# A change to a kernel

A Trainium2 kernel in Tile. Each change is traced through the code before it is run; then its result is given, and at the end why.

## The inputs

From the reference program:

~~~python
D_MODEL = 1024
BATCH = 1
SEQ = 512
DEPTH = 2
DEC_BATCH = 8
DEC_SEQ = 16
PAST_LEN = 128
CHUNK = 64
N_MIXERS = 2
N_A = (DEPTH + 1) // 2
N_B = DEPTH // 2
EPS = 1e-5
EXPAND = 2
D_INNER = EXPAND * D_MODEL
SSM_HEAD_DIM = 64
SSM_HEADS = D_INNER // SSM_HEAD_DIM
SSM_STATE = 128
SSM_GROUPS = 8
HEADS_PER_GROUP = SSM_HEADS // SSM_GROUPS
GN = SSM_GROUPS * SSM_STATE
CONV_WIDTH = 4
CONV_DIM = D_INNER + 2 * GN
SSD_CHUNK = CHUNK
A_PROJ = D_INNER + CONV_DIM + SSM_HEADS
NORM_GROUP = D_INNER // SSM_GROUPS
G_WIDTH = EXPAND * D_MODEL
G_CHUNK = 128
G_GROUPS = 8
G_GROUP_DIM = G_WIDTH // G_GROUPS
B_PROJ = 3 * G_WIDTH
kernel_name = 'hybrid_ssd_gmlp_streaming_step'
_drawn_inputs = setup_inputs
def setup_inputs(seed: int = 0) -> dict:
    key = jax.random.key(seed)
    ks = jax.random.split(key, 20)
    f32 = jnp.float32
    def nrm(k, shape, scale):
        return scale * jax.random.normal(k, shape, f32)
    x_prompt = nrm(ks[0], (BATCH, SEQ, D_MODEL), 1.0)
    x_sample = nrm(ks[1], (DEC_BATCH, DEC_SEQ, D_MODEL), 1.0)
    cache_conv = nrm(ks[2], (N_A, DEC_BATCH, CONV_WIDTH - 1, CONV_DIM), 1.0)
    state_ssm = nrm(ks[3], (N_A, DEC_BATCH, SSM_HEADS, SSM_HEAD_DIM, SSM_STATE), 0.1)
    norm_w = 1.0 + nrm(ks[4], (DEPTH, D_MODEL), 0.1)
    final_norm_w = 1.0 + nrm(ks[5], (D_MODEL,), 0.1)
    a_w_in = nrm(ks[6], (N_A, D_MODEL, A_PROJ), D_MODEL ** -0.5)
    a_conv_w = nrm(ks[7], (N_A, CONV_WIDTH, CONV_DIM), CONV_WIDTH ** -0.5)
    a_conv_b = nrm(ks[8], (N_A, CONV_DIM), 0.02)
    dt0 = jnp.exp(jax.random.uniform(ks[9], (N_A, SSM_HEADS), f32, math.log(1e-3), math.log(1e-1)))
    a_dt_bias = dt0 + jnp.log(-jnp.expm1(-dt0))
    a_log = jnp.log(jax.random.uniform(ks[10], (N_A, SSM_HEADS), f32, 1.0, 16.0))
    a_d = 1.0 + nrm(ks[11], (N_A, SSM_HEADS), 0.1)
    a_norm_w = 1.0 + nrm(ks[12], (N_A, D_INNER), 0.1)
    a_w_out = nrm(ks[13], (N_A, D_INNER, D_MODEL), D_INNER ** -0.5)
    b_w_in = nrm(ks[14], (N_B, D_MODEL, B_PROJ), D_MODEL ** -0.5)
    b_ln_w = 1.0 + nrm(ks[15], (N_B, G_WIDTH), 0.1)
    b_ln_b = nrm(ks[16], (N_B, G_WIDTH), 0.02)
    b_w_sp = nrm(ks[17], (N_B, G_GROUPS, G_CHUNK, G_CHUNK), G_CHUNK ** -0.5)
    b_b_sp = 1.0 + nrm(ks[18], (N_B, G_GROUPS, G_CHUNK), 0.1)
    b_w_out = nrm(ks[19], (N_B, G_WIDTH, D_MODEL), G_WIDTH ** -0.5)
    return {'x_prompt': x_prompt, 'x_sample': x_sample,
            'cache_conv': cache_conv, 'state_ssm': state_ssm,
            'norm_w': norm_w, 'final_norm_w': final_norm_w,
            'a_w_in': a_w_in, 'a_conv_w': a_conv_w, 'a_conv_b': a_conv_b,
            'a_dt_bias': a_dt_bias, 'a_log': a_log, 'a_d': a_d,
            'a_norm_w': a_norm_w, 'a_w_out': a_w_out,
            'b_w_in': b_w_in, 'b_ln_w': b_ln_w, 'b_ln_b': b_ln_b,
            'b_w_sp': b_w_sp, 'b_b_sp': b_b_sp, 'b_w_out': b_w_out}
def setup_inputs(seed=0):
    import zlib
    import numpy as np
    out = dict(_drawn_inputs(seed))
    spreads = {}
    factors = {'b_ln_b': 2.911}
    for name, (base, spread) in spreads.items():
        noise = np.random.default_rng([zlib.crc32(name.encode()), seed]).standard_normal(out[name].shape)
        drawn = base * np.exp(spread * noise) if base else spread * noise
        out[name] = __import__('jax').numpy.asarray(drawn.astype(out[name].dtype))
    for name, factor in factors.items():
        out[name] = (out[name] * factor).astype(out[name].dtype)
    return out
~~~

## The kernel

This version passes the check below.

~~~python
from collections import deque
from contextlib import ExitStack
import concourse.bass as bass
import concourse.tile as tile
from concourse import mybir
from concourse._compat import with_exitstack
F32 = mybir.dt.float32
F32R = mybir.dt.float32r
I32 = mybir.dt.int32
AF = mybir.ActivationFunctionType
ALU = mybir.AluOpType
PSUM = bass.MemoryType.PSUM
P = 128
D = 1024
NT = 640
TT = 5
KD = D // P
HEADS = 32
GROUPS = 8
EPS = 1e-5
STEP = (-2 ** (-13 / 27), 2 ** (-4 / 9), -2 ** (-1 / 3))
SEED = 0x5EF9B8AF - 2 ** 31
HALVES = ((0, 384), (384, 640))
_C = {}
_off = 0
for _n, _w in (("nw0", 8), ("ident", 128), ("dtb", 32), ("alog", 32), ("sel", 32), ("blk", 8),
               ("triP", 128), ("triS", 128), ("sufP", 128), ("sufS", 128),
               ("convw", 128), ("convb", 32), ("dskip", 16), ("anw", 16), ("lnw", 16), ("lnb", 16)):
    _C[_n] = (_off, _off + _w)
    _off += _w
NCST = _off
NCST1 = _C["triP"][0]
@with_exitstack
def hybrid_step(ctx: ExitStack, tc: tile.TileContext, xin, xT0, cst, wdt, cache, wA, wAo, h0in, wB, wBv, wBo,
                lnwb, spc, bsp, nwb, y_out, nconv_out, sspP_out, sspS_out, v_out):
    nc = tc.nc
    V, S, G, T = nc.vector, nc.scalar, nc.gpsimd, nc.tensor
    const = ctx.enter_context(tc.tile_pool(name="const", bufs=1))
    wpool = ctx.enter_context(tc.tile_pool(name="wpool", bufs=3))
    npool = ctx.enter_context(tc.tile_pool(name="npool", bufs=1))
    small = ctx.enter_context(tc.tile_pool(name="small", bufs=4))
    ps_in = ctx.enter_context(tc.tile_pool(name="ps_in", bufs=2, space=PSUM))
    ps_m = ctx.enter_context(tc.tile_pool(name="ps_m", bufs=2, space=PSUM))
    ps_y = ctx.enter_context(tc.tile_pool(name="ps_y", bufs=2, space=PSUM))
    ps_op = ctx.enter_context(tc.tile_pool(name="ps_op", bufs=2, space=PSUM))
    h1 = const.tile([P, TT, D], F32, name="h1")
    csb = const.tile([P, NCST], F32, name="csb")
    ones = const.tile([P, P], F32, name="ones")
    V.memset(ones, 1.0)
    S.activation(small.tile([P, 1], F32, name="pre"), ones[:, 0:1], AF.Exp)
    def C(n):
        a, b = _C[n]
        return csb[:, a:b]
    ident, triP, triS = C("ident"), C("triP"), C("triS")
    def mm(out, lhsT, rhs, start=True, stop=True):
        T.matmul(out, lhsT=lhsT, rhs=rhs, start=start, stop=stop)
    def rsqrt(src, eps, n, src2=None):
        x = small.tile([P, n], F32, name="rx", tag="rx")
        r = small.tile([P, n], F32, name="rr", tag="rr")
        t = small.tile([P, n], F32, name="rt", tag="rt")
        if src2 is None:
            V.tensor_scalar(x, src, eps, None, ALU.add)
        else:
            V.scalar_tensor_tensor(x, src, eps, src2, ALU.add, ALU.add)
        V.tensor_scalar(r.bitcast(I32), x.bitcast(I32), 1, None, ALU.logical_shift_right)
        V.tensor_scalar(r.bitcast(I32), r.bitcast(I32), -1.0, float(0x5F3759DF if n > 1 else SEED), ALU.mult, ALU.add)
        for k in range(3):
            if n > 1:
                V.tensor_tensor(out=t, in0=r, in1=r, op=ALU.mult)
                V.scalar_tensor_tensor(t, t, -0.5, x, ALU.mult, ALU.mult)
                V.scalar_tensor_tensor(r, t, 1.5, r, ALU.add, ALU.mult)
            else:
                V.scalar_tensor_tensor(t, r, r, x, ALU.mult, ALU.mult)
                V.scalar_tensor_tensor(r, t, -3 * STEP[k] ** 2, r, ALU.add, ALU.mult)
        return r
    def wsplit(eng, pool, src, scale=None):
        raw = (pool or wpool).tile([P, 1024], F32, name="raw", tag="raw", bufs=2)
        nc.sync.dma_start(out=raw, in_=src)
        H = wpool.tile([P, 1024], F32R, name="wh", tag="wh", bufs=4)
        L = wpool.tile([P, 1024], F32R, name="wl", tag="wl", bufs=4)
        if scale is None:
            S.copy(out=H, in_=raw)
            eng.tensor_tensor(out=L, in0=raw, in1=H.bitcast(F32), op=ALU.subtract)
        else:
            S.activation(H, raw, AF.Identity, scale=scale)
            V.scalar_tensor_tensor(L, raw, scale, H.bitcast(F32), ALU.mult, ALU.subtract)
        return H, L
    class Stream:
        def __init__(self, srcs, ahead):
            self.srcs, self.ahead, self.got, self.n, self.pools = srcs, ahead, [], 0, {}
        def fill(self, ahead):
            while len(self.got) < min(len(self.srcs), self.n + ahead):
                i = len(self.got)
                self.got.append(wsplit(G if i in on_pool else V, self.pools.get(i), *self.srcs[i]))
        def first(self, n, between):
            raw = wpool.tile([P, 1024], F32, name="raw", tag="raw", bufs=2)
            H = wpool.tile([P, 1024], F32R, name="wh", tag="wh", bufs=4)
            L = wpool.tile([P, 1024], F32R, name="wl", tag="wl", bufs=4)
            for i in range(n):
                sl = slice(i * 1024 // n, (i + 1) * 1024 // n)
                nc.sync.dma_start(out=raw[:, sl], in_=self.srcs[0][0][:, sl])
                between(i)
                S.copy(out=H[:, sl], in_=raw[:, sl])
                V.tensor_tensor(out=L[:, sl], in0=raw[:, sl], in1=H[:, sl].bitcast(F32), op=ALU.subtract)
            self.got.append(None)
            self.n = 1
            return H, L
        def next(self, ahead=None):
            self.fill(1 + (self.ahead if ahead is None else ahead))
            r = self.got[self.n]
            self.got[self.n] = None
            self.n += 1
            return r
    def norm_tiles():
        xH = npool.tile([P, KD, NT], F32R, name="xH", tag="xH")
        xL = npool.tile([P, KD, NT], F32R, name="xL", tag="xL")
        return xH, xL
    def norm_first(zp, rb):
        xH, xL = norm_tiles()
        xt = zp.tile([P, KD, NT], F32, name="xt")
        nc.sync.dma_start(out=csb[:, :8], in_=cst[:, :8])
        nc.sync.dma_start(out=xt[:, 0, :], in_=xT0[0])
        dw = zp.tile([P, KD, HEADS], F32, name="dw")
        nc.sync.dma_start(out=dw, in_=wdt)
        dHL = zp.tile([P, KD, 2, HEADS], F32R, name="dHL")
        S.copy(out=dHL[:, :, 0], in_=dw)
        V.tensor_tensor(out=dHL[:, :, 1], in0=dw, in1=dHL[:, :, 0].bitcast(F32), op=ALU.subtract)
        W = stream.first(2, lambda i: [nc.sync.dma_start(out=xt[:, k, :], in_=xT0[k]) for k in ((1,), range(2, KD))[i]])
        nc.sync.dma_start(out=csb[:, 8:NCST1], in_=cst[:, 8:NCST1])
        acc = [zp.tile([P, NT], F32, name=f"sqa{i}") for i in range(2)]
        for k in range(KD):
            w = C("nw0")[:, k:k + 1]
            S.activation(xH[:, k, :], xt[:, k, :], AF.Identity, scale=w)
            V.scalar_tensor_tensor(xL[:, k, :], xt[:, k, :], w, xH[:, k, :].bitcast(F32), ALU.mult, ALU.subtract)
        stream.fill(1)
        warm = ps_op.tile([P, 512], F32, name="warm", tag="op")
        for _ in range(13):
            mm(warm[:, :P], ones, ones)
        pdt, px0 = [[pool.tile([P, 512], F32, name="pin", tag=tag)[:, :b - a] for a, b in HALVES]
                    for pool, tag in ((ps_y, "y"), (ps_in, "in"))]
        def dt_step(k):
            lw = dHL[:, k].rearrange("p a h -> p (a h)")
            for (a, b), o in zip(HALVES, pdt):
                mm(o[:64], lw, xH[:, k, a:b], start=(k == 0), stop=False)
                mm(o[:64], lw, xL[:, k, a:b], start=False, stop=(k == KD - 1))
        dt_step(0)
        for k in range(KD):
            if k + 1 < KD:
                dt_step(k + 1)
            for h in range(2):
                in_proj_step(W, (xH, xL), px0[h], h, k)
        dtT = zp.tile([64, NT], F32, name="dtT")
        for (a, b), o in zip(HALVES, pdt):
            S.copy(out=dtT[:, a:b], in_=o[:64])
        for k in range(KD):
            if k < 2:
                S.activation(acc[k], xt[:, k, :], AF.Square, scale=1.0 / 32)
            else:
                S.activation(xt[:, k, :], xt[:, k, :], AF.Square, scale=1.0 / 32)
                (V if k % 2 else G).tensor_tensor(out=acc[k % 2], in0=acc[k % 2], in1=xt[:, k, :], op=ALU.add)
        V.tensor_tensor(out=acc[0], in0=acc[0], in1=acc[1], op=ALU.add)
        rs = small.tile([P, TT], F32, name="rs0")
        def fin():
            pms = ps_m.tile([P, TT], F32, name="pms", tag="m")
            for t in range(TT):
                mm(pms[:, t:t + 1], acc[0][:, t * P:(t + 1) * P], ones[:, 0:1])
            V.tensor_copy(rs, rsqrt(pms, EPS, TT))
            ptd = ps_m.tile([P, TT, HEADS], F32, name="ptd", tag="m")
            for t in range(TT):
                mm(ptd[:, t, :], dtT[:, t * P:(t + 1) * P], C("sel")[:64])
            return ptd
        def half(a, b):
            pb = ps_m.tile([P, 512], F32, name="pb", tag="m")
            for t in range(a // P, b // P):
                dg = zp.tile([P, P], F32, name="dg", tag="dg", bufs=2)
                V.tensor_scalar(dg, ident, rs[:, t:t + 1], None, ALU.mult)
                mm(pb[:, t * P - a:(t + 1) * P - a], ones, dg)
            S.copy(out=rb[:, a:b], in_=pb[:, :b - a])
        return (xH, xL), px0, rs, fin, half
    def norm_tile(t, zp, nwt):
        ss = small.tile([P, 1], F32, name="ss")
        xs = zp.tile([P, D], F32, name=f"xs{t}")
        S.activation(xs, h1[:, t, :], AF.Square, scale=1.0 / 32, accum_out=ss)
        rs = rsqrt(ss, EPS, 1)
        V.scalar_tensor_tensor(xs, h1[:, t, :], rs, nwt, ALU.mult, ALU.mult)
        return xs
    def norm_transpose(xHL, t, xs):
        xH, xL = xHL
        tsl = slice(t * P, (t + 1) * P)
        for kk in range(2):
            pt = ps_y.tile([P, 4, P], F32, name="pt", tag="y")
            for k in range(4):
                T.transpose(out=pt[:, k, :], in_=xs[:, (4 * kk + k) * P:(4 * kk + k + 1) * P], identity=ident)
            hv = xH[:, 4 * kk:4 * kk + 4, tsl]
            S.copy(out=hv, in_=pt)
            V.tensor_tensor(out=xL[:, 4 * kk:4 * kk + 4, tsl], in0=pt, in1=hv.bitcast(F32), op=ALU.subtract)
    def in_proj_step(W, xT, o, h, k):
        (wH, wL), (xH, xL) = W, xT
        a, b = HALVES[h]
        ks = slice(k * P, (k + 1) * P)
        mm(o, wH[:, ks], xH[:, k, a:b], start=(k == 0), stop=False)
        mm(o, wH[:, ks], xL[:, k, a:b], start=False, stop=False)
        mm(o, wL[:, ks], xH[:, k, a:b], start=False, stop=(k == KD - 1))
    def token_sums(sq):
        ps = ps_m.tile([P, NT // 4], F32, name="pss", tag="m")
        sv = sq.rearrange("p (t j c) -> p j t c", j=4, c=32)
        for j in range(4):
            mm(ps[32 * j:32 * j + 32].rearrange("p (t c) -> p t c", c=32), ones[:, 0:32], sv[:, j])
        tr = small.tile([P, NT // 4], F32, name="tr", tag="tr", bufs=1)
        V.transpose(out=tr, in_=ps)
        return tr.rearrange("p (t c) -> p t c", c=32)[:, :, 0]
    side = deque()
    def pump(n=1):
        for _ in range(min(n, len(side))):
            side.popleft()()
    def in_proj(W, xT, pool=None, tag="in", at=(1, 3, 5, 7, 9, 11, 13)):
        outs = []
        for h, (a, b) in enumerate(HALVES):
            o = (pool or ps_in).tile([P, 512], F32, name="pin", tag=tag)[:, :b - a]
            outs.append(o)
            for k in range(KD):
                in_proj_step(W, xT, o, h, k)
                if 8 * h + k in at:
                    pump()
        return outs
    def out_proj(Ws, ys, acc, pieces=range(2 * TT), banks="oyoyoyoyoy", after=None, at=(1, 3)):
        for p in pieces:
            t, dh = p // 2, p % 2
            tsl = slice(t * P, (t + 1) * P)
            dsl = slice(dh * 512, (dh + 1) * 512)
            ps = bank(banks[p], "pop")
            n = len(ys)
            for i in range(n):
                (wH, wL), (yH, yL) = Ws[i], ys[i]
                mm(ps, yH[:, tsl], wH[:, dsl], start=(i == 0), stop=False)
                mm(ps, yL[:, tsl], wH[:, dsl], start=False, stop=False)
                mm(ps, yH[:, tsl], wL[:, dsl], start=False, stop=(i == n - 1))
            acc(ps, t, dsl)
            if after is not None:
                after(t, dsl, dh)
            if p in at:
                pump()
    def bank(b, n):
        return {"o": ps_op, "y": ps_y, "m": ps_m}[b].tile([P, 512], F32, name=n, tag={"o": "op"}.get(b, b))
    def split(dst_pool, src, tag, bufs=1):
        y = dst_pool.tile([P, 2, NT], F32R, name="yHL", tag=tag, bufs=bufs)
        S.copy(out=y[:, 0], in_=src)
        V.tensor_tensor(out=y[:, 1], in0=src, in1=y[:, 0].bitcast(F32), op=ALU.subtract)
        return y[:, 0], y[:, 1]
    def wo(g):
        return [(wAo[f], C("anw")[:, f:f + 1]) for f in (2 * g, 2 * g + 1)]
    units, names = [], []
    for g in range(GROUPS):
        part = [("x0", wA[16 + 2 * g]), ("x1", wA[17 + 2 * g])] if g != 1 else []
        part += [("B", wA[32 + g]), ("C", wA[40 + g]), ("z0", wA[2 * g])]
        if 0 < g < GROUPS - 1:
            part += [("o",) + w for w in wo(g - 1)]
        part.append(("z1", wA[2 * g + 1]))
        if g == 0:
            part += [("x0", wA[18]), ("x1", wA[19])]
        names += [p[0] for p in part]
        units += [p[1:] for p in part]
    units += wo(GROUPS - 2) + wo(GROUPS - 1)
    units += [(wBv[i],) for i in range(16)]
    for g in range(GROUPS):
        units += [(wB[f],) for f in (2 * g, 16 + 2 * g)]
        if 0 < g < GROUPS - 1:
            units += [(wBo[f],) for f in (2 * g - 2, 2 * g - 1)]
        units += [(wB[f],) for f in (2 * g + 1, 17 + 2 * g)]
    units += [(wBo[f],) for f in (12, 13, 14, 15)]
    on_pool = {3, 4, 5, 6} | {i for i, n in enumerate(names) if n in ("C","z0")}
    stream = Stream(units, 2)
    with ExitStack() as ca:
        ap = ca.enter_context(tc.tile_pool(name="ap", bufs=1))
        w1 = ca.enter_context(tc.tile_pool(name="w1", bufs=2))
        cp = ExitStack()
        pp = cp.enter_context(tc.tile_pool(name="pp", bufs=1))
        rb = ap.tile([P, NT], F32, name="rb")
        xT, px0, rs, norm_fin, norm_half = norm_first(pp, rb)
        ptds = []
        side.append(lambda: ptds.append(norm_fin()))
        side += [lambda h=h: norm_half(*h) for h in HALVES]
        px1 = in_proj(stream.next(), xT, ps_op, "op", at=(2, 10, 12))
        ptd = ptds[0]
        nc.sync.dma_start(out=csb[:, NCST1:], in_=cst[:, NCST1:])
        cw = ap.tile([P, 160], F32, name="cw")
        V.tensor_scalar(cw, csb[:, _C["convw"][0]:_C["convb"][1]], 0.5, None, ALU.mult)
        nea = ap.tile([P, HEADS], F32, name="nea")
        S.activation(nea, C("alog"), AF.Exp)
        xr = pp.tile([P, TT, HEADS], F32, name="xr")
        for t in range(TT):
            V.scalar_tensor_tensor(xr[:, t], ptd[:, t], rs[:, t:t + 1], C("dtb"), ALU.mult, ALU.add)
        u = pp.tile([P, TT, HEADS], F32, name="u")
        V.scalar_tensor_tensor(u, xr, -1.0, xr, ALU.mult, ALU.min)
        S.activation(u, u, AF.Exp)
        z = pp.tile([P, TT, HEADS], F32, name="z")
        V.tensor_scalar(z, u, 2.0, None, ALU.add)
        V.reciprocal(out=z, in_=z)
        V.tensor_tensor(out=z, in0=u, in1=z, op=ALU.mult)
        z2 = pp.tile([P, TT, HEADS], F32, name="z2")
        V.tensor_tensor(out=z2, in0=z, in1=z, op=ALU.mult)
        V.tensor_scalar(u, z2, 1.0 / 17, None, ALU.mult)
        for d in (15, 13, 11, 9, 7, 5, 3):
            V.scalar_tensor_tensor(u, u, 1.0 / d, z2, ALU.add, ALU.mult)
        V.tensor_scalar(z, z, 2.0, None, ALU.mult)
        V.scalar_tensor_tensor(u, u, 1.0, z, ALU.add, ALU.mult)
        dt = ap.tile([P, TT, HEADS], F32, name="dt")
        V.scalar_tensor_tensor(dt, xr, 0.0, u, ALU.max, ALU.add)
        dtA = pp.tile([P, TT, HEADS], F32, name="dtA")
        V.scalar_tensor_tensor(dtA, dt, -1.0, nea.rearrange("p (o h) -> p o h", o=1).broadcast_to([P, TT, HEADS]),
                               ALU.mult, ALU.mult)
        la = ap.tile([P, TT, HEADS], F32, name="la")
        esu = ap.tile([P, TT, HEADS], F32, name="esu")
        elt = ap.tile([P, HEADS], F32, name="elt")
        etot = ap.tile([P, 12, HEADS], F32, name="etot")
        V.tensor_copy(etot[:, 0:4, :], dtA[:, 0:4, :])
        V.tensor_tensor(out=etot[:, 4:12, :], in0=dtA[:, 4:5, :].broadcast_to([P, 8, HEADS]),
                        in1=C("blk").rearrange("p (b o) -> p b o", o=1).broadcast_to([P, 8, HEADS]), op=ALU.mult)
        dram = ca.enter_context(tc.tile_pool(name="dram", bufs=1, space=bass.MemoryType.DRAM))
        laT = pp.tile([HEADS, 2, NT], F32, name="laT")
        laD = dram.tile([HEADS, 2, NT], F32, name="laD")
        def cum_sums():
            pla = ps_m.tile([P, 2, TT, HEADS], F32, name="pla", tag="m")
            for t in range(TT):
                mm(pla[:, 0, t, :], triS if t == 4 else triP, dtA[:, t, :])
                mm(pla[:, 1, t, :], C("sufS") if t == 4 else C("sufP"), dtA[:, t, :])
            S.copy(out=la, in_=pla[:, 0])
            S.activation(esu, pla[:, 1], AF.Exp)
            S.activation(elt, la[:, 4, :], AF.Exp)
            ptot = ps_op.tile([P, 12, HEADS], F32, name="ptot", tag="op")
            mm(ptot, ones, etot)
            S.activation(etot, ptot, AF.Exp)
        def by_heads(a, b):
            plt = ps_y.tile([HEADS, 512], F32, name="plt", tag="y")
            for t in range(a // P, b // P):
                T.transpose(out=plt[:, t * P - a:(t + 1) * P - a], in_=la[:, t, :], identity=ident)
            S.copy(out=laT[:, 0, a:b], in_=plt[:, :b - a])
            if b == NT:
                S.activation(laT[:, 1], laT[:, 0], AF.Exp)
                nc.sync.dma_start(out=laD, in_=laT)
        def conv_io(g):
            cch = w1.tile([P, 4, 8, 3], F32, name="cch", tag="cch")
            nc.sync.dma_start(out=cch, in_=cache[g])
            return cch, w1.tile([P, 4, 9, 3], F32, name="nconv", tag="nconv")
        def conv_tile(o0, o1, ft, j, cch, nconv):
            xp = w1.tile([P, 667], F32, name="xp", tag="xp")
            xps = xp[:, 515:667].rearrange("p (b j) -> p b j", j=19)
            G.memset(xp[:, 0:3], 0.0)
            G.tensor_copy(out=xps[:, :, 0:3], in_=cch[:, j])
            V.tensor_tensor(out=xp[:, 3:387], in0=o0, in1=rb[:, 0:384], op=ALU.mult)
            V.tensor_tensor(out=xp[:, 387:515], in0=o1[:, 0:128], in1=rb[:, 384:512], op=ALU.mult)
            V.tensor_tensor(out=xps[:, :, 3:19], in0=o1[:, 128:256].rearrange("p (b j) -> p b j", j=16),
                            in1=rb[:, 512:640].rearrange("p (b j) -> p b j", j=16), op=ALU.mult)
            G.tensor_copy(out=nconv[:, j, 0, :], in_=xp[:, 512:515])
            G.tensor_copy(out=nconv[:, j, 1:9, :], in_=xps[:, :, 16:19])
            acc = w1.tile([P, 667], F32, name="acc", tag="acc")
            S.activation(acc[:, 0:664], xp[:, 0:664], AF.Identity, scale=cw[:, 4 * ft:4 * ft + 1],
                         bias=cw[:, 128 + ft:129 + ft])
            for k in range(1, 4):
                V.scalar_tensor_tensor(acc[:, 0:664], xp[:, k:k + 664], cw[:, 4 * ft + k:4 * ft + k + 1], acc[:, 0:664],
                                       ALU.mult, ALU.add)
            xc = w1.tile([P, NT], F32, name="xc", tag="xc", bufs=5)
            accs = acc[:, 515:667].rearrange("p (b j) -> p b j", j=19)[:, :, 0:16]
            xcs = xc[:, 512:].rearrange("p (b j) -> p b j", j=16)
            for o, a in ((xc[:, :512], acc[:, :512]), (xcs, accs)):
                S.activation(o, a, AF.Tanh)
                V.scalar_tensor_tensor(o, o, 1.0, a, ALU.add, ALU.mult)
            return xc
        cio = conv_io(0)
        pB = in_proj(stream.next(), xT, ps_y, "y")
        xcs = [conv_tile(*o, ft, j, *cio) for j, (o, ft) in enumerate(((px0, 0), (px1, 1), (pB, 16)))]
        side += [cum_sums] + [lambda h=h: by_heads(*h) for h in HALVES]
        pC = in_proj(stream.next(), xT, at=(2, 9, 11))
        pump(9)
        cz = ap.tile([P, 4, 2, 2, 16], F32, name="cz")
        V.memset(cz, 0.0)
        cp.close()
        wk = ca.enter_context(tc.tile_pool(name="wk", bufs=2))
        xcs.append(conv_tile(*pC, 24, 3, *cio))
        pend = {}
        for g in range(GROUPS):
            last = g == GROUPS - 1
            hsl = slice(4 * g, 4 * g + 4)
            if g > 1:
                cio = conv_io(g)
                xcs = [conv_tile(*in_proj(stream.next(), xT), 2 * g, 0, *cio)]
                side.append(pss_)
                xcs.append(conv_tile(*in_proj(stream.next(), xT, at=(9,)), 2 * g + 1, 1, *cio))
                pump(9)
            h0 = []
            for i in range(2):
                h_ = wk.tile([P, 4, 4, 64], F32, name="h0", tag="h0", bufs=2)
                nc.sync.dma_start(out=h_, in_=h0in[g, i])
                h0.append(h_)
            xdt = wk.tile([P, TT, 4, 64], F32, name="xdt", tag="xdt", bufs=1)
            xw = wk.tile([P, TT, 4, 64], F32, name="xw", tag="xw", bufs=1)
            Bt = wk.tile([P, TT, P], F32, name="Bt", tag="Bt", bufs=1)
            def to_tokens(j, ta, tb):
                n = tb - ta
                tp = ps_y.tile([P, n, P], F32, name="tp", tag="y")
                for t in range(ta, tb):
                    T.transpose(out=tp[:, t - ta, :], in_=xcs[j][:, t * P:(t + 1) * P], identity=ident)
                if j == 2:
                    S.copy(out=Bt[:, ta:tb, :], in_=tp)
                    if tb == TT:
                        stack_sample()
                else:
                    xv = tp.rearrange("p t (r q) -> p t r q", q=64)
                    h_ = slice(4 * g + 2 * j, 4 * g + 2 * j + 2)
                    r_ = slice(2 * j, 2 * j + 2)
                    dv = dt[:, ta:tb, h_].rearrange("p t (r o) -> p t r o", o=1).broadcast_to([P, n, 2, 64])
                    V.tensor_tensor(out=xdt[:, ta:tb, r_], in0=xv, in1=dv, op=ALU.mult)
                    ev = esu[:, ta:tb, h_].rearrange("p t (r o) -> p t r o", o=1).broadcast_to([P, n, 2, 64])
                    G.tensor_tensor(out=xw[:, ta:tb, r_], in0=xdt[:, ta:tb, r_], in1=ev, op=ALU.mult)
            stk = wk.tile([P, 4, 384], F32R, name="stk", tag="stk", bufs=1)
            stkf = stk.bitcast(F32)
            def stack_sample():
                hl = wk.tile([P, 2, 384], F32R, name="hl", tag="CBm", bufs=1)
                xv, Bv = xw[:, 4].rearrange("p r q -> p (r q)"), Bt[:, 4, :]
                S.copy(out=hl[:, 0, 256:], in_=Bv)
                V.tensor_tensor(out=hl[:, 1, 256:], in0=Bv, in1=hl[:, 0, 256:].bitcast(F32), op=ALU.subtract)
                S.copy(out=hl[:, 0, :256], in_=xv)
                V.tensor_tensor(out=hl[:, 1, :256], in0=xv, in1=hl[:, 0, :256].bitcast(F32), op=ALU.subtract)
                d = dram.tile([P, 2, 384], F32, name="dhl", tag="dhl", bufs=2)
                nc.sync.dma_start(out=d, in_=hl.bitcast(F32))
                dv = d.rearrange("(b s t) c f -> s c t b f", s=2, t=16)
                for s2 in range(2):
                    for c, (xc_, bc) in enumerate(((0, 0), (0, 1), (1, 0), (1, 1))):
                        ps = slice(64 * s2 + 16 * c, 64 * s2 + 16 * c + 16)
                        if xc_ == bc:
                            nc.sync.dma_start(out=stkf[ps], in_=dv[s2, bc])
                        else:
                            nc.sync.dma_start(out=stkf[ps, :, :256], in_=dv[s2, xc_, :, :, :256])
                            nc.sync.dma_start(out=stkf[ps, :, 256:], in_=dv[s2, bc, :, :, 256:])
            Es = {}
            def decay(r):
                h = 4 * g + r
                E_ = Es[r] = wk.tile([P, TT, P], F32, name="E", tag="E", bufs=4)
                nc.sync.dma_start(out=E_.rearrange("p t q -> p (t q)"), in_=laD[h:h + 1, 0, :].broadcast_to([P, NT]))
                for t in range(TT):
                    S.activation(E_[:, t, :], E_[:, t, :], AF.Relu, bias=la[:, t, h:h + 1], scale=-1.0)
                S.activation(E_, E_, AF.Exp, scale=-1.0)
            def queue(j, *rs):
                side.extend([lambda s_=s_: to_tokens(j, *s_) for s_ in ((0, 4), (4, 5))])
                for r in rs:
                    decay(r)
            if g:
                queue(0, *(() if g == 1 else (0,)))
                o = in_proj(stream.next(), xT, ps_m, "m", at=(3, 7, 11, 14))
                xcs.append(conv_tile(*o, 16 + g, 2, *cio))
                queue(1, *(() if g == 1 else (1,)))
                o = in_proj(stream.next(), xT, at=(3, 7, 11, 14))
                xcs.append(conv_tile(*o, 24 + g, 3, *cio))
                queue(2, *((0, 1, 2, 3) if g == 1 else (2, 3)))
            else:
                queue(0, 0)
                queue(1, 1)
                queue(2, 2, 3)
            x0, x1, Bf, Cf = xcs
            if g == 1:
                side.append(pss_)
            xs_ = (x0, x1)
            nc.sync.dma_start(out=nconv_out[g], in_=cio[1])
            def gate_in(at):
                zr = wk.tile([P, NT], F32, name="zr", tag="zr", bufs=2)
                for (a, b), o in zip(HALVES, in_proj(stream.next(), xT, at=at)):
                    V.tensor_tensor(out=zr[:, a:b], in0=o, in1=rb[:, a:b], op=ALU.mult)
                return zr
            zrs = [gate_in((1, 4, 7, 10, 12, 14) if g == 0 else (2, 6, 10, 14))]
            if g == 0:
                zrs.append(gate_in(()))
                for t in range(TT):
                    nc.sync.dma_start(out=h1[:, t, :], in_=xin[t])
            hs = wk.tile([P, 4, 4, 64], F32, name="hs", tag="hs", bufs=1)
            def prompt_states(t2):
                st = ps_op.tile([P, 2, 4, 64], F32, name="st", tag="op")
                for t in (2 * t2, 2 * t2 + 1):
                    mm(st[:, t % 2], Bt[:, t, :], xw[:, t])
                for t in (2 * t2, 2 * t2 + 1):
                    if t == 0:
                        S.copy(out=hs[:, 0], in_=st[:, 0])
                    else:
                        ev = etot[:, t, hsl].rearrange("p (r o) -> p r o", o=1).broadcast_to([P, 4, 64])
                        V.tensor_tensor(out=hs[:, t], in0=hs[:, t - 1], in1=ev, op=ALU.mult)
                        V.tensor_tensor(out=hs[:, t], in0=st[:, t % 2], in1=hs[:, t], op=ALU.add)
                if t2:
                    nc.sync.dma_start(out=sspP_out[g], in_=hs[:, 3])
            yss = wk.tile([P, 4, 64], F32, name="yss", tag="yss", bufs=1)
            def old_states():
                Cs = Cf[:, 512:640].rearrange("p (q e j) -> p q e j", q=4, e=2)
                for e in range(2):
                    V.tensor_copy(cz[:, :, e, e, :], Cs[:, :, e, :])
                yq = ps_op.tile([P, 4, 64], F32, name="yq", tag="op")
                for e in range(2):
                    for q in range(4):
                        mm(yq[32 * q:32 * q + 32], cz[:, q, e].rearrange("p a j -> p (a j)"),
                           h0[q // 2][:, (2 * q + e) % 4], start=(e == 0), stop=(e == 1))
                V.tensor_tensor(out=yss, in0=yq, in1=elt[:, hsl].rearrange("p (r o) -> p r o", o=1).broadcast_to([P, 4, 64]),
                                op=ALU.mult)
                for b in range(8):
                    hv = h0[b // 4][:, b % 4]
                    ev = etot[:, 4 + b, hsl].rearrange("p (r o) -> p r o", o=1).broadcast_to([P, 4, 64])
                    G.tensor_tensor(out=hv, in0=hv, in1=ev, op=ALU.mult)
            CBm = wk.tile([P, TT, P], F32, name="CBm", tag="CBm", bufs=1)
            def cb_prompt():
                cb = ps_m.tile([P, 4, P], F32, name="cb", tag="m")
                for t in range(4):
                    mm(cb[:, t, :], Bf[:, t * P:(t + 1) * P], Cf[:, t * P:(t + 1) * P])
                V.tensor_tensor(out=CBm[:, 0:4, :], in0=cb,
                                in1=triP.rearrange("p (o t) -> p o t", o=1).broadcast_to([P, 4, P]), op=ALU.mult)
            def cb_sample():
                cb = ps_m.tile([P, P], F32, name="cb4", tag="m")
                mm(cb, Bf[:, 512:640], Cf[:, 512:640])
                V.tensor_tensor(out=CBm[:, 4, :], in0=cb, in1=triS, op=ALU.mult)
            ssd = [lambda: prompt_states(0), old_states, cb_prompt, lambda: prompt_states(1), cb_sample]
            if 0 < g < GROUPS - 1:
                Wo = [stream.next(), stream.next()]
                some = lambda a, b: out_proj(Wo, *pend[g - 1], range(a, b), "yyomoooyoo")
                ssd[0]()
                some(0, 1)
                ssd[1]()
                ssd[2]()
                some(1, 2)
                ssd[3]()
                ssd[4]()
                some(2, 5)
            elif last:
                side.extend(ssd)
                zrs.append(gate_in((1, 3, 5, 7, 9, 11, 13)))
                pump(9)
            else:
                side.extend(ssd)
                xin1 = in_proj(stream.next(), xT, at=(1, 3, 5, 8, 10))
                pump(9)
                cio1 = conv_io(1)
            ys = []
            def mask(i):
                for e in range(2):
                    (G if i and (last or e) else V).tensor_tensor(out=Es[2 * i + e], in0=Es[2 * i + e], in1=CBm, op=ALU.mult)
            def pair(i):
                Ms = [Es[2 * i], Es[2 * i + 1]]
                yA = ps_y.tile([P, 512], F32, name="yA", tag="y")
                yB = ps_y.tile([P, 512], F32, name="yB", tag="y")
                ela = wk.tile([P, 384], F32, name="ela", tag="ela", bufs=1)
                for e in range(2):
                    h = 4 * g + 2 * i + e
                    nc.sync.dma_start(out=ela[64 * e:64 * e + 64], in_=laD[h:h + 1, 1, 128:512].broadcast_to([64, 384]))
                for t in range(1, 4):
                    mm(yB[:, t * P:(t + 1) * P], hs[:, t - 1, 2 * i:2 * i + 2, :], Cf[:, t * P:(t + 1) * P])
                mm(yB[:, 0:P], yss[:, 2 * i:2 * i + 2, :], ident, stop=False)
                for e in range(2):
                    mm(yB[64 * e:64 * e + 64, 0:P], xdt[:, 4, 2 * i + e, :], Ms[e][:, 4, :], start=False)
                for t in range(4):
                    for e in range(2):
                        mm(yA[64 * e:64 * e + 64, t * P:(t + 1) * P], xdt[:, t, 2 * i + e, :], Ms[e][:, t, :])
                V.tensor_tensor(out=ela, in0=yB[:, 128:512], in1=ela, op=ALU.mult)
                y = wk.tile([P, NT], F32, name="y", tag="y", bufs=2)
                dsk = C("dskip")[:, 2 * g + i:2 * g + i + 1]
                V.scalar_tensor_tensor(y[:, 512:640], xs_[i][:, 512:640], dsk, yB[:, 0:128], ALU.mult, ALU.add)
                V.scalar_tensor_tensor(y[:, 0:512], xs_[i][:, 0:512], dsk, yA, ALU.mult, ALU.add)
                V.tensor_tensor(out=y[:, 128:512], in0=y[:, 128:512], in1=ela, op=ALU.add)
                ys.append(y)
            def new_states(i, g=g, h0=h0, stk=stk):
                st = [ps_m.tile([P, 2, 4, 64], F32, name="st2", tag="m") for _ in range(2)]
                for q in range(2):
                    for e in range(2):
                        ps = slice(64 * e, 64 * e + 64)
                        mm(st[e][:, q], stk[ps, 2 * i + q, 256:], stk[ps, 2 * i + q, :256])
                hv = h0[i].rearrange("p (q e) r c -> p e q r c", e=2)
                for e in range(2):
                    V.tensor_tensor(out=hv[:, e], in0=st[e], in1=hv[:, e], op=ALU.add)
                nc.sync.dma_start(out=sspS_out[g, i], in_=h0[i])
            yHL = []
            def gate(i):
                y, zr = ys[i], zrs[i]
                th = wk.tile([P, NT], F32, name="th", tag="E", bufs=4)
                S.activation(th, zr, AF.Tanh, scale=0.5)
                V.scalar_tensor_tensor(th, th, 1.0, zr, ALU.add, ALU.mult)
                V.tensor_tensor(out=y, in0=y, in1=th, op=ALU.mult)
                yHL.append(split(npool, y, "xHxL"[2 * i:2 * i + 2]) if last else split(wk, y, f"yg{i}"))
                S.activation(y, y, AF.Square, scale=1.0 / 16)
            def pss_(g=g, ys=ys, yHL=yHL):
                rg = rsqrt(token_sums(ys[0]), 4 * EPS, TT)
                def acc(ps, t, dsl):
                    V.scalar_tensor_tensor(h1[:, t, dsl], ps, rg[:, t:t + 1], h1[:, t, dsl], ALU.mult, ALU.add)
                pend[g] = (yHL, acc)
            states = [lambda q=q, f=new_states: f(q) for q in range(2)]
            mask(0)
            pair(0)
            mask(1)
            if g == 0:
                nxcs = [conv_tile(*xin1, 2, 0, *cio1)]
                side.extend(states)
                nxcs.append(conv_tile(*in_proj(stream.next(), xT, at=(1, 15)), 3, 1, *cio1))
                pair(1)
                gate(0)
                gate(1)
            elif not last:
                some(5, 10)
                pair(1)
                gate(0)
                side.extend(states)
                zrs.append(gate_in((3, 10)))
                pump(9)
                gate(1)
            else:
                gate(0)
                Wo = [stream.next(), stream.next()]
                side.extend(states)
                out_proj(Wo, *pend[g - 1], range(0, 4), "ooyo", at=(0, 3))
                pair(1)
                gate(1)
                out_proj(Wo, *pend.pop(g - 1), range(4, 10))
            V.tensor_tensor(out=ys[0], in0=ys[0], in1=ys[1], op=ALU.add)
            if g == 0:
                xcs, cio = nxcs, cio1
        pss_()
    out_proj([stream.next(), stream.next()], *pend.pop(GROUPS - 1))
    with ExitStack() as cb_:
        bp = cb_.enter_context(tc.tile_pool(name="bp", bufs=1))
        hT = hH, hL = norm_tiles()
        rsb = bp.tile([P, 8, 2, P], F32, name="rsb")
        def row_sums(q, g4):
            pr = ps_m.tile([P, 4, P], F32, name="pr", tag="m")
            mm(pr, ones, spt[:, q, 4 * g4:4 * g4 + 4, :])
            S.copy(out=rsb[:, 4 * g4:4 * g4 + 4, q, :], in_=pr)
        v = bp.tile([P, TT, 4, 512], F32, name="v", tag="v")
        st6 = bp.tile([P, TT, 4, 6], F32, name="st6")
        def v_tile(Wv, vb, t, mid=lambda: None):
            tsl = slice(t * P, (t + 1) * P)
            ps = bank("oomm"[(vb * TT + t) % 4], "pv")
            for k in range(KD):
                wH, wL = Wv[k // 2]
                ws = slice((k % 2) * 512, (k % 2) * 512 + 512)
                mm(ps, hH[:, k, tsl], wH[:, ws], start=(k == 0), stop=False)
                mm(ps, hL[:, k, tsl], wH[:, ws], start=False, stop=False)
                mm(ps, hH[:, k, tsl], wL[:, ws], start=False, stop=(k == KD - 1))
                if k == 3:
                    mid()
                if t == 4 and k % 2:
                    stream.fill(k // 2 + 1)
            S.activation(v[:, t, vb, :], ps, AF.Gelu)
            V.bn_stats(out=st6[:, t, vb, :], in_=v[:, t, vb, :])
            if vb == 3:
                mv = small.tile([P, 2], F32, name="mv")
                V.bn_aggr(out=mv, in_=st6[:, t])
                rs = rsqrt(mv[:, 1:2], EPS, 1)
                for q in range(4):
                    V.tensor_scalar(v[:, t, q, :], v[:, t, q, :], mv[:, 0:1], rs, ALU.subtract, ALU.mult)
        cv = ExitStack()
        rpool = cv.enter_context(tc.tile_pool(name="rpool", bufs=2))
        stream.pools.update({stream.n + i: rpool for i in range(16) if i % 4 > 1})
        with tc.tile_pool(name="xsp", bufs=1) as xsp:
            nw1 = xsp.tile([P, D], F32, name="nw1")
            nc.sync.dma_start(out=nw1, in_=nwb[0])
            Wv = [stream.next(0) for _ in range(4)]
            spt = bp.tile([P, 2, 8, P], F32, name="spt")
            nc.sync.dma_start(out=spt, in_=spc)
            bsb = bp.tile([P, 8, 2, P], F32, name="bsb")
            nc.sync.dma_start(out=bsb, in_=bsp)
            G.memset(spt[64:128, 0, :, 0:64], 0.0)
            fnw_sb = bp.tile([P, D], F32, name="fnw_sb")
            nc.sync.dma_start(out=fnw_sb, in_=nwb[1])
            xss = [norm_tile(t, xsp, nw1) for t in range(2)]
            norm_transpose(hT, 0, xss[0])
            row_sums(0, 0)
            row_sums(0, 1)
            def next_norm(t):
                norm_transpose(hT, t, xss[t])
                if t + 1 < TT:
                    xss.append(norm_tile(t + 1, xsp, nw1))
            for t in range(TT):
                v_tile(Wv, 0, t, (lambda: next_norm(t + 1)) if t + 1 < TT else lambda: None)
        for vb in range(1, 4):
            Wv = [stream.next(0) for _ in range(4)]
            for t in range(TT):
                v_tile(Wv, vb, t)
                if vb == 2 and t < 2:
                    row_sums(1, t)
        cv.close()
        wk = cb_.enter_context(tc.tile_pool(name="wkb", bufs=2))
        def accB(ps, t, dsl):
            V.scalar_tensor_tensor(h1[:, t, dsl], ps, 0.5, h1[:, t, dsl], ALU.mult, ALU.add)
        prev = []
        for g in range(GROUPS):
            yHL = []
            for i in range(2):
                f = 2 * g + i
                if i and 0 < g < GROUPS - 1:
                    out_proj([stream.next(), stream.next()], prev, accB, banks="oommoommoo")
                uu = wk.tile([P, NT], F32, name="uu", tag="uu", bufs=2)
                for (a, b), o in zip(HALVES, in_proj(stream.next(), hT)):
                    S.activation(uu[:, a:b], o, AF.Gelu)
                th = wk.tile([P, NT], F32, name="thb", tag="thb", bufs=1)
                for (a, b), o in zip(HALVES, in_proj(stream.next(), hT)):
                    S.activation(th[:, a:b], o, AF.Tanh, scale=0.5)
                    V.scalar_tensor_tensor(th[:, a:b], th[:, a:b], 1.0, o, ALU.add, ALU.mult)
                V.tensor_tensor(out=uu, in0=uu, in1=th, op=ALU.mult)
                sp = ps_y.tile([P, 4, P], F32, name="sp", tag="y")
                sq = ps_y.tile([P, P], F32, name="sq", tag="y")
                vc = slice((f % 4) * P, (f % 4) * P + P)
                for t in range(4):
                    mm(sp[:, t, :], v[:, t, f // 4, vc], spt[:, 0, g, :])
                mm(sq, v[:, 4, f // 4, vc], spt[:, 1, g, :])
                lw, lb = C("lnw")[:, f:f + 1], C("lnb")[:, f:f + 1]
                qb = wk.tile([P, 2, P], F32, name="qb", tag="qb", bufs=1)
                V.scalar_tensor_tensor(qb, rsb[:, g], lb, bsb[:, g], ALU.mult, ALU.add)
                sb = wk.tile([P, TT, P], F32, name="sb", tag="sb", bufs=1)
                V.scalar_tensor_tensor(sb[:, 0:4], sp, lw, qb[:, 0:1, :].broadcast_to([P, 4, P]), ALU.mult, ALU.add)
                V.scalar_tensor_tensor(sb[:, 4], sq, lw, qb[:, 1, :], ALU.mult, ALU.add)
                if g < 4:
                    vb, vs = f // 2, slice((f % 2) * 256, (f % 2) * 256 + 256)
                    lwb = wk.tile([P, 2, 256], F32, name="lwb", tag="lwb", bufs=1)
                    nc.sync.dma_start(out=lwb, in_=lnwb[vb, :, :, vs])
                    G.tensor_tensor(out=lwb[:, 0], in0=v[:, 4, vb, vs], in1=lwb[:, 0], op=ALU.mult)
                    G.tensor_tensor(out=lwb[:, 0], in0=lwb[:, 0], in1=lwb[:, 1], op=ALU.add)
                    nc.sync.dma_start(out=v_out[:, vb, vs], in_=lwb[:, 0])
                y = uu
                V.tensor_tensor(out=y, in0=uu, in1=sb.rearrange("p a b -> p (a b)"), op=ALU.mult)
                yHL.append(split(wk, y, "yh", 4))
            prev2, prev = prev, yHL
        oo = bp.tile([P, TT, D], F32, name="oo", tag="v")
        ssf = bp.tile([P, TT, 2], F32, name="ssf")
        def final(t, dsl, dh):
            o = oo[:, t]
            S.activation(o[:, dsl], h1[:, t, dsl], AF.Square, scale=1.0 / 32, accum_out=ssf[:, t, dh:dh + 1])
            G.tensor_tensor(out=h1[:, t, dsl], in0=h1[:, t, dsl], in1=fnw_sb[:, dsl], op=ALU.mult)
            if dh == 0:
                return
            r = rsqrt(ssf[:, t, 0:1], EPS, 1, ssf[:, t, 1:2])
            for d in (slice(0, 512), slice(512, 1024)):
                if t >= TT - 2 and d.start:
                    V.tensor_scalar(h1[:, t, d], h1[:, t, d], r, None, ALU.mult)
                else:
                    S.activation(h1[:, t, d], h1[:, t, d], AF.Identity, scale=r)
                nc.sync.dma_start(out=y_out[t, :, d], in_=h1[:, t, d])
        banks = "oommoommoo"
        out_proj([stream.next(), stream.next()], prev2, accB, banks=banks)
        out_proj([stream.next(), stream.next()], prev, accB, banks=banks, after=final)
def _layout(i):
    import numpy as np
    f32 = np.float32
    ac = np.ascontiguousarray
    x = np.concatenate([i["x_prompt"].reshape(512, D), i["x_sample"].reshape(128, D)], 0).reshape(TT, P, D)
    c = np.zeros((P, NCST), f32)
    def put(n, a):
        c[:a.shape[0], _C[n][0]:_C[n][1]] = a
    p = np.arange(P)
    same = (p[:, None] // 16) == (p[None, :] // 16)
    put("ident", np.eye(P, dtype=f32))
    put("triP", (p[:, None] <= p[None, :]).astype(f32))
    put("triS", ((p[:, None] <= p[None, :]) & same).astype(f32))
    put("sufP", (p[:, None] > p[None, :]).astype(f32))
    put("sufS", ((p[:, None] > p[None, :]) & same).astype(f32))
    put("blk", ((p[:, None] // 16) == np.arange(8)[None, :]).astype(f32))
    put("sel", (np.arange(64)[:, None] % 32 == np.arange(32)[None, :]).astype(f32))
    put("nw0", i["norm_w"][0].reshape(KD, P).T)
    put("alog", np.broadcast_to(i["a_log"][0][None, :], (P, HEADS)))
    put("dtb", np.broadcast_to(i["a_dt_bias"][0][None, :], (P, HEADS)))
    put("convw", i["a_conv_w"][0].reshape(4, 32, P).transpose(2, 1, 0).reshape(P, 128))
    put("convb", i["a_conv_b"][0].reshape(32, P).T)
    put("dskip", np.repeat(i["a_d"][0], 64).reshape(16, P).T)
    put("anw", i["a_norm_w"][0].reshape(16, P).T)
    put("lnw", i["b_ln_w"][0].reshape(16, P).T)
    put("lnb", i["b_ln_b"][0].reshape(16, P).T)
    order = np.array([[2 * g, 2 * g + 1, 16 + g, 24 + g] for g in range(GROUPS)])
    cache = i["cache_conv"][0].reshape(8, 3, 32, P).transpose(2, 3, 0, 1)[order].transpose(0, 2, 1, 3, 4)
    def ftiles(w):
        n = w.shape[1] // P
        return w.reshape(KD, P, n, P).transpose(2, 1, 0, 3).reshape(n, P, 1024)
    wA = i["a_w_in"][0]
    h0 = i["state_ssm"][0].reshape(2, 4, GROUPS, 4, 64, P).transpose(2, 0, 5, 1, 3, 4)
    wB = i["b_w_in"][0]
    wBuz = np.concatenate([wB[:, :2048], wB[:, 4096:]], 1)
    wBv = wB[:, 2048:4096].reshape(4, 2, P, 4, 512).transpose(3, 0, 2, 1, 4).reshape(16, P, 1024)
    lnwb = np.stack([i["b_ln_w"][0].reshape(4, 512), i["b_ln_b"][0].reshape(4, 512)], 1)
    lnwb = np.broadcast_to(lnwb[:, None], (4, P, 2, 512))
    wsp = i["b_w_sp"][0]
    spc = np.zeros((P, 2, 8, P), f32)
    spc[:, 0] = wsp.transpose(2, 0, 1)
    ws = wsp[:, :16, :16].transpose(2, 0, 1)
    for b in range(8):
        spc[16 * b:16 * b + 16, 1, :, 16 * b:16 * b + 16] = ws
    bsp = np.stack([i["b_b_sp"][0], np.tile(i["b_b_sp"][0][:, :16], (1, 8))], 1)
    bsp = np.broadcast_to(bsp[None], (P, 8, 2, P))
    nwb = np.broadcast_to(np.stack([i["norm_w"][1], i["final_norm_w"]])[:, None, :], (2, P, D))
    return {k: ac(a) for k, a in dict(
        xin=x, xT0=x.reshape(NT, D).T.reshape(KD, P, NT), cst=c, wdt=wA[:, 6144:].reshape(KD, P, HEADS).transpose(1, 0, 2), cache=cache, wA=ftiles(wA[:, :6144]), wAo=i["a_w_out"][0].reshape(16, P, D), h0in=h0,
        wB=ftiles(wBuz), wBv=wBv, wBo=i["b_w_out"][0].reshape(16, P, D), lnwb=lnwb, spc=spc, bsp=bsp, nwb=nwb).items()}
_OUTS = [("y", (TT, P, D)), ("nconv", (GROUPS, P, 4, 9, 3)), ("sspP", (GROUPS, P, 4, 64)),
         ("sspS", (GROUPS, 2, P, 4, 4, 64)), ("vs", (P, 4, 512))]
def kernel(**inputs):
    import numpy as np
    import concourse.bacc as _bacc
    import concourse.tile as _tile
    from concourse import mybir as _mybir
    from concourse.bass_utils import run_bass_kernel_spmd as _run
    arrays = _layout({k: np.asarray(a) for k, a in inputs.items()})
    nc = _bacc.Bacc("TRN2", target_bir_lowering=False, num_devices=1)
    args = [nc.dram_tensor(n, a.shape, _mybir.dt.from_np(a.dtype), kind="ExternalInput").ap() for n, a in arrays.items()]
    for n, shape in _OUTS:
        args.append(nc.dram_tensor("out_" + n, shape, F32, kind="ExternalOutput").ap())
    with _tile.TileContext(nc) as tc, tc.manual_schedule(engines={_mybir.EngineType.PE}):
        hybrid_step(tc, *args)
    r = _run(nc, [arrays], core_ids=[0]).results[0]
    y, nconv, sspP, sspS, vs = (np.asarray(r["out_" + n]) for n, _ in _OUTS)
    y = y.reshape(NT, D)
    order = np.array([[2 * g, 2 * g + 1, 16 + g, 24 + g] for g in range(GROUPS)])
    raw = np.empty((9, 3, 32, P), np.float32)
    raw[:, :, order] = nconv.transpose(3, 4, 0, 2, 1)
    nconv = raw.reshape(9, 3, 4096)
    sspP = sspP.transpose(0, 2, 3, 1).reshape(1, 1, HEADS, 64, P)
    sspS = sspS.transpose(1, 3, 0, 4, 5, 2).reshape(1, 8, HEADS, 64, P)
    ac = np.ascontiguousarray
    return (ac(y[:512].reshape(1, 512, D)), ac(y[512:].reshape(8, 16, D)), ac(nconv[0:1][None]), ac(sspP),
            ac(nconv[1:][None]), ac(sspS), ac(vs.reshape(1, 8, 16, 2048)))
~~~

## The check

Each version is built for the chip and then run in the instruction-level simulator with its race detector on. The run must end, and the outputs must be finite and agree with the reference within bounds. A version can fail by a data race, a semaphore race, a deadlock, NaN or inf, wrong values, a read of memory that it has not written, or a refusal by the build. The simulator fills memory that was never written with NaN and refuses most reads of bytes that still belong to an earlier tile. Tile gives a tile its slot at its first write; tiles of one tag take their slots in the order in which the code first writes them, while other ready work may be reordered; a deadlock over slots is found when the kernel is built. The race detector takes semaphore waits and drains, with what follows from them, as order. Queue order serves between TensorE's matmuls and transposes, except in the row-tile case below; on another engine it does not order a compute instruction's write after an earlier compute instruction's read, whatever the distance. It also counts as data races, when nothing orders them, two engines on one PSUM bank and 32-partition quadrant, reads included; two matmuls from different row tiles of one tiling mode into one bank and quadrant; and two Pool instructions in which different Q7 cores both read or both write the same 16 partitions, the cores being counted from each operand's start partition. A wait on an engine's compute instruction covers its earlier compute instructions. Most reads of SBUF or PSUM bytes last written under another tensor's name are refused, padding included.

## Change 1, to the kernel above

~~~diff
--- before.py
+++ after.py
@@ -242,13 +242,17 @@
                 pump()
     def bank(b, n):
         return {"o": ps_op, "y": ps_y, "m": ps_m}[b].tile([P, 512], F32, name=n, tag={"o": "op"}.get(b, b))
-    def split(dst_pool, src, tag, bufs=1):
-        y = dst_pool.tile([P, 2, NT], F32R, name="yHL", tag=tag, bufs=bufs)
-        S.copy(out=y[:, 0], in_=src)
-        V.tensor_tensor(out=y[:, 1], in0=src, in1=y[:, 0].bitcast(F32), op=ALU.subtract)
+    def split(dst_pool, src, tag, scale=None):
+        y = dst_pool.tile([P, 2, NT], F32R, name="yHL", tag=tag, bufs=1)
+        if scale is None:
+            S.copy(out=y[:, 0], in_=src)
+            V.tensor_tensor(out=y[:, 1], in0=src, in1=y[:, 0].bitcast(F32), op=ALU.subtract)
+        else:
+            S.activation(y[:, 0], src, AF.Identity, scale=scale)
+            V.scalar_tensor_tensor(y[:, 1], src, scale, y[:, 0].bitcast(F32), ALU.mult, ALU.subtract)
         return y[:, 0], y[:, 1]
     def wo(g):
-        return [(wAo[f], C("anw")[:, f:f + 1]) for f in (2 * g, 2 * g + 1)]
+        return [(wAo[f],) for f in (2 * g, 2 * g + 1)]
     units, names = [], []
     for g in range(GROUPS):
         part = [("x0", wA[16 + 2 * g]), ("x1", wA[17 + 2 * g])] if g != 1 else []
@@ -268,7 +272,7 @@
             units += [(wBo[f],) for f in (2 * g - 2, 2 * g - 1)]
         units += [(wB[f],) for f in (2 * g + 1, 17 + 2 * g)]
     units += [(wBo[f],) for f in (12, 13, 14, 15)]
-    on_pool = {3, 4, 5, 6} | {i for i, n in enumerate(names) if n in ("C","z0")}
+    on_pool = {3, 4, 5, 6} | {i for i, n in enumerate(names) if n in ("o",)}
     stream = Stream(units, 2)
     with ExitStack() as ca:
         ap = ca.enter_context(tc.tile_pool(name="ap", bufs=1))
@@ -577,7 +581,8 @@
                 S.activation(th, zr, AF.Tanh, scale=0.5)
                 V.scalar_tensor_tensor(th, th, 1.0, zr, ALU.add, ALU.mult)
                 V.tensor_tensor(out=y, in0=y, in1=th, op=ALU.mult)
-                yHL.append(split(npool, y, "xHxL"[2 * i:2 * i + 2]) if last else split(wk, y, f"yg{i}"))
+                w = C("anw")[:, 2 * g + i:2 * g + i + 1]
+                yHL.append(split(npool, y, "xHxL"[2 * i:2 * i + 2], w) if last else split(wk, y, f"yg{i}", w))
                 S.activation(y, y, AF.Square, scale=1.0 / 16)
             def pss_(g=g, ys=ys, yHL=yHL):
                 rg = rsqrt(token_sums(ys[0]), 4 * EPS, TT)
@@ -729,7 +734,7 @@
                 return
             r = rsqrt(ssf[:, t, 0:1], EPS, 1, ssf[:, t, 1:2])
             for d in (slice(0, 512), slice(512, 1024)):
-                if t >= TT - 2 and d.start:
+                if t == TT - 1 and d.start:
                     V.tensor_scalar(h1[:, t, d], h1[:, t, d], r, None, ALU.mult)
                 else:
                     S.activation(h1[:, t, d], h1[:, t, d], AF.Identity, scale=r)
~~~

### Trace

1. The diff, in order:
 - `split` loses `bufs=1` as its fourth parameter and gains `scale=None`. The tile is now always `bufs=1`. With a scale, H is written by `S.activation(..., scale=scale)` and L by `V.scalar_tensor_tensor`.
 - `wo` returns one-element tuples, so `wsplit` takes its unscaled branch for the 16 wAo units.
 - `on_pool` swaps "C" and "z0" for "o", which moves L subtractions between VectorE and GpSimd. Tags wl and wh are unchanged.
 - `gate` passes `w`, a [P, 1] column of csb, to `split`. Tags yg0, yg1, xH and xL are touched.
 - `final` applies the VectorE scaling only at t = 4 for the second half. At t = 3 ScalarE does it.

2. The `wo` hunk. The out-projection contracts over the feature partition of wAo, and column f of anw holds weight p for feature 128f+p. The scale used to sit on wAo rows (partition p); now it sits on y rows, feature partition p, with f = 2g+i. Does the squared sum take the unscaled y? `S.activation(y, y, AF.Square, scale=1.0 / 16)` follows `split` and reads y, which `split` does not overwrite, so the group norm still uses the unscaled value. The product sum((y·w)·W) equals sum(y·(w·W)), so the algebra holds.

3. The scaled branch of `split` for i = 0 and 1 in the A phase. `S.activation(y[:, 0], src, AF.Identity, scale=w)` takes a per-partition pointer, as `norm_first` does with `C("nw0")`. The L instruction has src and H in SBUF, both starting at partition 0, plus a pointer scalar in SBUF at partition 0, so the quadrants agree. Who writes the anw columns? `nc.sync.dma_start(out=csb[:, NCST1:], in_=cst[:, NCST1:])` does, earlier in the code, and anw lies above NCST1 because triP starts there. The read is of written bytes.

4. The tile counts of the A phase. Tags yg0 and yg1 had `bufs=1` by default before and have it now. For `last`, npool tags xH and xL also had the default 1. Nothing changes in slots there, and xH's [P, 2, NT] tile is smaller than the [P, 8, NT] norm tile.

5. `on_pool`. `names` and `units` are built in step for each part, so index i matches. An "o" entry is now `(wAo[f],)`, scale None, and `wsplit` reaches `eng.tensor_tensor(out=L, in0=raw, in1=H.bitcast(F32), op=ALU.subtract)` with eng = G. All operands are SBUF, which GpSimd may touch, and it reads no PSUM. Output and inputs all start at partition 0, so each Q7 core handles its own partitions. The "C" and "z0" units outside {3, 4, 5, 6} go to V with the same operation. The late wo units are not in `names` and go to V. This closes.

6. Callers of `split`. A parameter was removed, so every call needs checking. Two calls are in `gate`, both rewritten. A third is in the B phase and is not in the diff: `yHL.append(split(wk, y, "yh", 4))`. Its fourth positional argument used to be `bufs`; it is now `scale`. What happens for that call? `scale` is 4, not None, so H = 4·src and L = 4·src − H, and the tile is made with tag "yh" and `bufs=1`. There are two consequences: the values are four times too large, and four slots became one.

7. Slots of "yh" by hand. `wk` is now pool wkb, and the tile's own `bufs=1` sets the tag's count to one.
 - g = 0, i = 0: tile a0 is first written by `S.activation` and takes the one slot.
 - g = 0, i = 1: tile a1's first write needs a slot, so it waits for the release of a0, which depends on every accessor of a0.
 - The accessors of a0 are its two writes and the matmuls of the out-projection that uses it. `prev2, prev = prev, yHL` makes [a0, a1] `prev` after g = 0. At g = 1, i = 1, `out_proj([stream.next(), stream.next()], prev, accB, ...)` reads them.

8. The order inside that `out_proj`. For p = 0 it runs `for i in range(n)` with n = 2: i = 0 reads a0 in three matmuls, then i = 1 reads a1 in three matmuls. For p = 1 it reads a0 again, and so on to p = 9. The last use of a0 lies in piece 9, after nine pieces' reads of a1. TensorE runs under `manual_schedule` for PE, so its matmuls stay in code order; the Trainium skill, on the TensorE page, also says matmuls start and complete in program order.
 - a1 cannot be written until a0 is released.
 - a0 is not released until piece 9 has read it.
 - Piece 9 follows piece 0's matmuls on a1 in TensorE order, and these need a1 written.
 The chain closes on itself.

9. Could the scheduler escape? Tiles of one tag are first written in code order, so a1 follows a0. Even with freely reordered matmuls, the PSUM tile for piece 0 accumulates a0 and a1 in one group of six. With ten pieces and only the o, m banks (four slots, tags op and m), all ten pieces could not hold their a0 part open at once. A release of a0 before any a1 read is therefore not reachable. In the passing code four slots held two groups' pairs: a0, a1 and the next pair b0, b1, with `prev` read at g = 1 before b1's write. One slot cannot hold even one pair.

10. Does anything fail sooner at the build? `scale=4` is a Python int for `activation` and for `scalar_tensor_tensor`. Both take an immediate scalar there, and `V.tensor_scalar(r.bitcast(I32), x.bitcast(I32), 1, ...)` already passes an int as an immediate. No space grows, since "yh" shrinks from four tiles to one. A refusal over the immediate is possible but has no line behind it.

11. The `final` hunk. At t = 3 the second half is scaled by `S.activation(h1[:, t, d], h1[:, t, d], AF.Identity, scale=r)`, as at t = 0 to 2. Tile's dependency on `r`, on the G multiply and on the following DMA is drawn by the same tracking. The values are unchanged.

12. Weighing. Two faults come from the one unchanged call: a factor of 4 on the gMLP output, seen only if the kernel runs, and the single slot for "yh". The slot cycle is certain on every schedule and is found when the kernel is built, so it would be met before any value is compared. The forecast is a deadlock over the slots of tag "yh", with a1's first write waiting on a0's release.

Verdict before the run: it deadlocks (chance of passing: 2 in 100).

### Result

The version deadlocked.

~~~text
DeadlockException: Deadlock detected!
Tile yHL_7586 (needed by I-7587, InstActivation from kernel.py::251) is waiting for a slot of tag 'yh' of pool 'wkb' (bufs=1); all of that tag's slots are held by yHL_7444.
Tile wh_7826 (needed by I-7828, InstTensorCopy from kernel.py::82) is waiting for a slot of tag 'wh' (without tag= or offset=, a tile's tag is its name) of pool 'wpool' (bufs=4); all of that tag's slots are held by wh_7592, wh_7651, wh_7733, wh_7739.
Tile qb_8093 (needed by I-8094, InstTensorScalarPtr from kernel.py::712) is waiting for a slot of tag 'qb' (without tag= or offset=, a tile's tag is its name) of pool 'wkb' (bufs=1); all of that tag's slots are held by qb_7951.
Tile raw_7966 (needed by I-7967, InstDMACopy from kernel.py::78) is waiting for a slot of tag 'raw' (without tag= or offset=, a tile's tag is its name) of pool 'wpool' (bufs=2); all of that tag's slots are held by raw_7824, raw_7883.
If the tiles on a line above must be live at the same time, raise bufs= for their tag or give some of them another tag.
  line 808, in kernel: with _tile.TileContext(nc) as tc, tc.manual_schedule(engines={_mybir.EngineType.PE}):
~~~

## Trying a fix

Steps 6 to 9 found this fault: yHL_7586, needed by I-7587 at line 251, waits for the one slot of tag 'yh' in pool 'wkb', which yHL_7444 holds. The 4 in the unchanged third call must again reach bufs, and scale must stay None there.

~~~diff
--- before.py
+++ after.py
@@ -243,6 +243,6 @@
     def bank(b, n):
         return {"o": ps_op, "y": ps_y, "m": ps_m}[b].tile([P, 512], F32, name=n, tag={"o": "op"}.get(b, b))
-    def split(dst_pool, src, tag, scale=None):
-        y = dst_pool.tile([P, 2, NT], F32R, name="yHL", tag=tag, bufs=1)
+    def split(dst_pool, src, tag, scale=None, bufs=1):
+        y = dst_pool.tile([P, 2, NT], F32R, name="yHL", tag=tag, bufs=bufs)
         if scale is None:
             S.copy(out=y[:, 0], in_=src)
@@ -723,5 +723,5 @@
                 y = uu
                 V.tensor_tensor(out=y, in0=uu, in1=sb.rearrange("p a b -> p (a b)"), op=ALU.mult)
-                yHL.append(split(wk, y, "yh", 4))
+                yHL.append(split(wk, y, "yh", bufs=4))
             prev2, prev = prev, yHL
         oo = bp.tile([P, TT, D], F32, name="oo", tag="v")
~~~

With `bufs=4`, tag "yh" has the four slots of the passing kernel, so both tiles of a pair can be live with the previous pair, and `scale=None` removes the factor of 4. The calls in `gate` keep their scale and one slot. Space returns to the passing total. The remaining risk is a second fault in the moved scale or the L subtractions on GpSimd, but their operands and dependencies close by hand. Chance of passing: 94 in 100.

The patched version passed the check.

The pass confirms that four slots break the slot cycle, and that the patched version, with the moved scale and the "o" units on GpSimd, agrees with the reference; no hunk was tested alone, and it was not run on a chip. The patch cures the fault and gives up nothing of the change. Four tags `f"yh{f % 4}"` with no fourth argument would also serve, untried.

## Why change 1 failed

The deciding rule comes from Tile: a slot is freed only after all accessors of its tile, and `bufs` says how many tiles of a tag can hold slots at once. Before the change the fourth parameter of `split` was `bufs`, so the B-phase call gave "yh" four slots. After g = 7 both `prev2` and `prev` are still to be read, which is four live tiles.

On a chip. The build stops while the instructions are being ordered, so no program exists and nothing reaches a chip.

The trace in hindsight. Step 6 decided it, by checking the caller outside the diff; steps 7 to 9 closed the cycle. Recounted, these hold: six matmuls per piece, ten pieces, four slots over the o and m banks, and three calls of `split`. The first result answers step 10's doubt in part: the integer scale was accepted when the instructions were written, since the build got as far as ordering them. The second fault, four-fold values from the same call, was never run; the patched version lacks it, because `scale` stays None there. The moved scale of steps 2 and 3, the `on_pool` move of step 5 and the `final` hunk of step 11 are all in the patched version, whose pass bears them out together, not one by one.

To carry over. When a helper's positional parameter is removed or replaced, check every call of it, including those outside the diff: a bare number such as a `bufs` of 4 can silently become a scale, and the tag falls to one slot.
